# A change to a kernel

A Trainium2 kernel in raw Bass. Each change is traced through the code before it is run; then its result is given, and at the end why.

## The inputs

From the reference program:

~~~python
D_MODEL = 1024
BATCH = 1
SEQ = 512
DEPTH = 1
CHUNK = 64
N_META = 16
EPS = 1e-6
POOL_GROUPS = 4
POOL_WINDOWS = (2, 4, 8, 16)
POOL_WIDTH = D_MODEL // 4
POOL_GDIM = POOL_WIDTH // POOL_GROUPS
CONV_WIDTH = D_MODEL // 4
CONV_KSIZE = 31
FOX_HEADS = 8
FOX_HEAD_DIM = 64
FOX_WIDTH = FOX_HEADS * FOX_HEAD_DIM
Q_BLOCK = 128
N_BRANCH = 3
IN_SPLITS = (POOL_WIDTH, CONV_WIDTH, CONV_WIDTH, FOX_WIDTH, FOX_WIDTH, FOX_WIDTH, FOX_HEADS, N_BRANCH * D_MODEL)
N_IN = sum(IN_SPLITS)
N_GROUPS = 4
EXPERTS_PER_GROUP = 4
N_EXPERTS = N_GROUPS * EXPERTS_PER_GROUP
TOP_K = 2
EXPERT_HIDDEN = D_MODEL // 4
DEPTH_2 = 2
HEAD_DIM = 64
N_HEADS = D_MODEL // HEAD_DIM
A_KV_HEADS = 4
CMP_BLOCK = 32
CMP_STRIDE = 16
CMP_HIDDEN = 256
SEL_BLOCK = 64
N_SELECT = 16
WINDOW_A = 512
QUERY_BLOCK = 128
B_KV_HEADS = 2
WINDOW_B = 128
N_A_LAYERS = max(1, DEPTH_2 // 2)
D_FF = 2816
CONV_WIDTH_2 = 3
ROPE_THETA = 10000.0
NEG = -1e30
FORCE = 1e6
A_IN_COLS = sum(A_SPLIT)
def setup_inputs(seed=0):
    out = dict(first_inputs(seed))
    for name, value in second_inputs(seed + 1).items():
        if name != "x":
            out[name + "_2"] = value
    return out
def setup_inputs(seed=0):
    import zlib
    import numpy as np
    out = dict(_drawn_inputs(seed))
    spreads = {}
    factors = {'pool_b': 4.098,
     'conv_b': 4.715,
     'conv_ln_g': 3.561,
     'conv_ln_b': 4.772,
     'router_g_b': 3.297,
     'router_e_b': 8.0,
     'norm_attn_2': 7.506,
     'norm_ffn_2': 2.764,
     'kv_norm_2': 8.0,
     'b_sinks_2': 20.997,
     'ffn_conv_b_2': 2.81,
     'final_norm_2': 8.075}
    for name, (base, spread) in spreads.items():
        noise = np.random.default_rng([zlib.crc32(name.encode()), seed]).standard_normal(out[name].shape)
        drawn = base * np.exp(spread * noise) if base else spread * noise
        out[name] = jnp.asarray(drawn.astype(out[name].dtype))
    for name, factor in factors.items():
        out[name] = (out[name] * factor).astype(out[name].dtype)
    return out
~~~

## The kernel

This version passes the check below. Parts that the changes do not touch are left out, as marked.

~~~python
from contextlib import ExitStack
import numpy as np
import concourse.bass as bass
from concourse import mybir
F32 = mybir.dt.float32
F32R = mybir.dt.float32r
ALU = mybir.AluOpType
ACT = mybir.ActivationFunctionType
AX = mybir.AxisListType.X
P = 128
D = 1024
C = D // P
SEQ, META = 512, 16
T1, T2 = SEQ + META, SEQ
HALF = T1 // 2
QT = SEQ // P
HD = 64
EPS = 1e-6
NEG = -1e30
KC = 8
# ... lines 21 to 24 left out
N_EXP, EXP_HID = 16, 256
NH, A_G, B_G = 16, 4, 2
CMP_B, CMP_S, CMP_HID = 32, 16, 256
NC = SEQ // CMP_S - CMP_B // CMP_S + 1
# ... lines 29 to 37 left out
U = {}
N_UNITS = 0
for _name, _count in PARTS:
    U[_name] = N_UNITS
    N_UNITS += _count
RAW, SPLIT = 4, 2
# ... lines 44 to 64 left out
R = {}
N_RES = 0
for _name, _count in STAGES:
    R[_name] = N_RES
    N_RES += _count
HEAD = 4
PAIRS = 4
# ... lines 72 to 79 left out
FOX_ITEMS = [(half, t) for half in range(2) for t in range(QT + 1)]
NSA_ITEMS = [(half, t, b) for half in range(2) for t in range(QT) for b in range(3)]
SWA_ITEMS = [(half, t) for half in range(2) for t in range(QT)]
ITEMS = {"fox": FOX_ITEMS, "nsa0": NSA_ITEMS, "nsa1": NSA_ITEMS, "swa": SWA_ITEMS}
CHUNKS = {"fox": 4, "nsa0": 4, "nsa1": 4, "swa": 8}
DEPTH = {"fox": 3, "nsa0": 4, "nsa1": 4, "swa": 4}
LAG = {"fox": 3, "nsa0": 3, "nsa1": 3, "swa": 3}
FOX_BANK = [0, 1, 2, 3, 0, 2, 3, 0, 1, 2]
FOX_PROBS = [0, 1, 2, 0, 1, 2, 0, 1, 2, 3]
MASKS = {"fox": 1, "nsa0": 1, "nsa1": 1, "swa": 2}
A0, Q0, O0, M0 = {}, {}, {}, {}
# ... lines 91 to 111 left out
S0 = {_name: sum(list(SUMS.values())[:_i]) for _i, _name in enumerate(SUMS)}
ADD0 = {_name: _i * (C - 2) for _i, _name in enumerate(("n2", "nf0", "na1", "nf_1", "nfin"))}
ROPE0 = {"rope2": 1, "k3": 13, "q3": 14}
DONE0 = {"fg": 0, "ln": 1, "router": 3, "ffn0": 4, "ffn1": 4 + FC}
def build(nc, stream, x_in, vecs_in, consts_in, invcnt_in, out):
    with ExitStack() as ctx:
        def sb(name, shape, dt=F32):
            return ctx.enter_context(nc.sbuf_tensor(name, shape, dt))
        def sem(name):
            return ctx.enter_context(nc.semaphore(name))
        arena_at = (nc.sbuf_base + 31) // 32 * 32
        sb("arena", [P, 2 * FC * SEQ])
# ... lines 124 to 126 left out
        raw = sb("raw", [P, RAW, UNIT])
        w_hi = sb("w_hi", [P, SPLIT, UNIT], F32R)
        w_lo = sb("w_lo", [P, SPLIT, UNIT], F32R)
        XH = sb("x_hi", [P, C, T1], F32R)
        XL = sb("x_lo", [P, C, T1], F32R)
        H = sb("resid", [P, C, T1])
        EV = sb("staged", [P, EV_SLOTS, 2 + T1])
        TS = sb("scratch", [P, 3, T1])
        SQ = sb("squares", [P, 2, T1])
        vecs = sb("vecs", [P, N_VEC])
        consts = sb("consts", [P, N_CONST])
        gate48 = sb("gate48", [P, QT, 3 * NH])
# ... lines 139 to 144 stand in the diff
        cursor = [o_bytes]
        def over(name, shape, dt=F32, at=None):
            size = 4
            for s in shape[1:]:
                size *= s
            start = cursor[0] if at is None else at
            if at is None:
                cursor[0] += -(-size // 32) * 32
            assert start + size <= end_bytes, (name, start + size, end_bytes)
            return nc.alloc_sbuf_tensor_at(name, shape, dt, offset=arena_at + start)
        Q1 = over("q1", [P, 4, T1])
        K1 = over("k1", [P, 4, T1])
        V1 = over("v1", [P, QT + 1, FOX_W])
        nf_at = cursor[0]
        NF = over("neg_cum_logf", [P, FOX_H, T1], F32R)
        OT1 = over("o_tok1", [P, QT + 1, FOX_W])
# ... lines 161 to 176 left out
        VSEL = over("v_sel", [P, QT, 2 * P])
        VWIN = over("v_win", [P, QT, 2 * P])
        KCMP = over("k_cmp", [P, 2, 32])
        VCMP = over("v_cmp", [P, A_G, HD])
        HIDC = over("cmp_hidden", [P, 2, A_G * NC])
# ... lines 182 to 187 left out
        BLKH = over("cmp_blocks_hi", [P, CMP_B // 2, A_G * NC], F32R, at=q2_at)
        BLKL = over("cmp_blocks_lo", [P, CMP_B // 2, A_G * NC], F32R, at=q2_at + CMP_B // 2 * A_G * NC * 4)
# ... lines 190 to 194 left out
        PS = ctx.enter_context(nc.psum_tensor("psum", [P, 8, 512], F32))
# ... lines 196 to 221 left out
        rope_ready = sem("rope_ready")
        q_staged = sem("q_staged")
        zeros_written = sem("zeros_written")
        rows_moved = sem("rows_moved")
        masked = sem("masked")
        sum_inverted = sem("sum_inverted")
        weigh_ready = sem("weigh_ready")
        s_done = sem("s_done")
# ... lines 230 to 232 left out
        pt_ready = sem("pt_ready")
        o_done = sem("o_done")
        o_ready = sem("o_ready")
        def const(name, width=None, rows=P, start=0):
            a = C0[name] + start
            return consts[0:rows, a:a + (width if width else dict(CONSTS)[name])]
        def vec(name, i=0):
            return vecs[:, V0[name] + i:V0[name] + i + 1]
# ... lines 241 to 245 left out
        def staged(e, width, shift=2):
# ... lines 247 to 257 left out
        QSTAGE = SQ
        def home(kind, i, n):
            return (i, n) if n >= 0 else (i - 1 if isinstance(i, int) else i + -1, n + len(ITEMS[kind]))
        def exists(kind, i, n):
            return n < len(ITEMS[kind]) and (n >= 0 or not isinstance(i, int) or i > 0)
        def number(kind, i, n, per=1, count=A0):
            return at(i, len(ITEMS[kind]) * per, count[kind] + n * per)
        def chunk_queries(kind, i):
            if kind == "fox":
                return Q1[:, i, :]
            if kind == "swa":
                return Q3[:, i, :]
            return Q2[:, at(i, 1, 4 * int(kind[3])), :]
        def queries(kind, n):
            half, t = ITEMS[kind][n][0:2]
            q0 = P * t if kind != "fox" else META + P * (t - 1) if t else 0
            return QSTAGE[:, half, q0:q0 + P]
        def keys_of(kind, i, n):
            half, t = ITEMS[kind][n][0:2]
            if kind == "fox":
                return K1[:, i, 0:META + P * t], META + P * t
            if kind == "swa":
                first = max(t - 1, 0)
                return K3[:, first * P:(t + 1) * P], P * (t + 1 - first)
            gp, b = int(kind[3]), ITEMS[kind][n][2]
# ... lines 283 to 285 left out
        def key_tiles(kind, n):
            t = ITEMS[kind][n][1]
            if kind == "fox":
                return [(META + P * j, P, P * j, j + 1) for j in range(t)] + [(0, META, None, 0)]
            if kind == "swa":
                first = max(t - 1, 0)
                return [(P * (j - first), P, P * (j - first), j) for j in range(first, t + 1)]
            if ITEMS[kind][n][2] == 0:
                return [(0, NC, 0, 0)]
            return [(P * j, P, P * j, j) for j in range(t + 1)]
        def values(kind, i, n, width, j):
            half = ITEMS[kind][n][0]
            if kind == "fox":
                return V1[0:width, j, bass.ds(at(i, P, half * HD), HD)]
            if kind == "swa":
                return V3[:, j, half * HD:(half + 1) * HD]
            g, b = 2 * int(kind[3]) + half, ITEMS[kind][n][2]
            return VCMP[0:NC, g, :] if b == 0 else (VSEL if b == 1 else VWIN)[:, j, g * HD:(g + 1) * HD]
        def scores(kind, n):
            if kind == "fox":
                return PS[:, 0:4, :].rearrange("p a n -> p (a n)")[:, 512 * FOX_BANK[n]:512 * FOX_BANK[n] + (528 if n % 5 == 4 else 512)]
            return PS[:, n % 4, :]
        def probs(kind, n):
            return EV[:, FOX_PROBS[n] if kind == "fox" else n % 4, 2:2 + T1]
        def turned(n):
            return PS[:, 4 + n % 2, :]
        def outs(kind, n):
            return PS[:, 6 + (n // 3 if kind in ("nsa0", "nsa1") else n) % 2, :]
        def turned_copy(n, rows, col):
            return TS[:, 2, (n % 2) * P:(n % 2) * P + rows] if col is None else TS[:, n % 2, col:col + rows]
        def weights(n):
            return TS[:, 2, (n % 4) * P:(n % 4 + 1) * P]
        def token_tiles1():
            return [(0, 1, 0, META)] + [(META + P * i, 0, P * i, P) for i in range(QT)]
        def turning_order(count):
            order = [(0, False)]
# ... lines 322 to 326 left out
        def _(sp):
# ... lines 328 to 334 left out
            with sp.Fori(1, N_UNITS // RAW) as i:
# ... lines 336 to 341 left out
            for c in range(0, C, 2):
                sp.wait_ge(h_ready, C + c + 2)
                sp.dma_start(out[:, c:c + 2, :], H[:, c:c + 2, META:T1]).then_inc(stored, 16)
            sp.wait_ge(stored, 16 * C // 2)
        @block.gpsimd
        def _(pool):
# ... lines 348 to 354 left out
            def split_unit(slot, n, loads, free):
# ... lines 356 to 358 left out
                pool.tensor_tensor(w_hi[:, slot % SPLIT, :], raw[:, slot, :], vec("one").to_broadcast([P, UNIT]), ALU.mult).then_inc(hi_split, 1)
# ... lines 360 to 371 left out
        def _(pe):
# ... lines 373 to 375 left out
            def three(outs_, slot, k, moving, start, stop):
                for p, (wt, part) in enumerate(((w_hi, 0), (w_hi, 1), (w_lo, 0))):
                    for o, m in zip(outs_, moving):
                        last = pe.matmul(o, wt[:, slot, k * P:(k + 1) * P], m[part], start=start and p == 0, stop=stop and p == 2,
                                         skip_group_check=True)
# ... lines 381 to 387 left out
            def unit(n, slot, r, rslot, t, src, ready=None, chunks=range(KC), first=True, last=True, ends=True):
# ... lines 389 to 392 left out
                for j, k in enumerate(chunks):
# ... lines 394 to 396 left out
                    mm = three(out_of(rslot, t), slot, k, moving_of(hi, lo, t), first and j == 0, last and j == len(chunks) - 1)
                mm.then_inc(unit_used if ends else lin_done, 1)
            def two_units(n, r, t, src, ready):
# ... lines 400 to 402 left out
                for k in range(KC):
                    pe.wait_ge(ready[0], ready[1] + (k + 1))
                    hi, lo = src(k)
                    for u in range(2):
                        mm = three(out_of((r + u) % PAIRS, t), (n + u) % SPLIT, k, moving_of(hi, lo, t), k == 0, k == KC - 1)
                        if k == KC - 1:
                            mm.then_inc(unit_used, 1)
            def x_of(t):
                return lambda k: (XH[:, k, T1 - t:T1], XL[:, k, T1 - t:T1])
            def turn(r, source, t):
                take_pair(r)
                tiles = token_tiles1() if t == T1 else [(P * i, 0, P * i, P) for i in range(QT)]
                for first, bank, col, rows in tiles:
                    mm = pe.transpose(pair(r)[0:rows, bank, col:col + P], source[:, first:first + rows], ident)
                mm.then_inc(lin_done, 1)
# ... lines 418 to 425 left out
            def norm_sum(stage, r, t, chunks=C):
                take_pair(r)
                for c in range(chunks):
                    s = SQ0[stage] + c
                    pe.wait_ge(sq_ready, s + 1)
                    for o, a in ((0, 0), (1, HALF)) if t == T1 else ((0, 0),):
                        w = HALF if t == T1 else T2
                        mm = pe.matmul(pair(r)[:, o, 0:w], const("ones"), SQ[:, s % 2, a:a + w],
                                       start=c == 0, stop=c == chunks - 1, skip_group_check=True)
                    mm.then_inc(sq_used, 1)
            def rotate(e, r, width=T2):
                take_pair(r)
                pe.matmul(pair(r)[:, 0, 0:width], const("rot"), staged(e, width), start=True, stop=True).then_inc(lin_done, 1)
            def rope_chunks(n0, r0, e0, count, src, ready=None):
                for c in range(count + 1):
                    if ready is not None and c < 2:
                        if c == 0:
                            two_units(n0, r0, T2, src, ready)
                    elif c < count:
                        r = r0 + 2 * c - (1 if c else 0)
                        unit(n0 + c, (n0 + c) % SPLIT, r, r % PAIRS, T2, src)
# ... lines 447 to 450 left out
            def attention(kind, results):
                body, depth, lag = len(ITEMS[kind]), DEPTH[kind], LAG[kind]
                nsa = kind in ("nsa0", "nsa1")
                def step(i, n):
                    if exists(kind, i, n):
                        a = number(kind, i, n)
                        q = queries(kind, n)
                        k, keys = keys_of(kind, i, n)
                        if n % (body // 2) == 0:
                            pe.wait_ge(q_staged, at(i, 2, 2 * Q0[kind] + 1 + n // (body // 2)))
                        if exists(kind, i, n - depth):
                            pe.wait_ge(p_ready, a + (1 - depth))
                        for c in range(0, keys, 512):
                            w = min(512, keys - c)
                            mm = pe.matmul(scores(kind, n)[:, c:c + w], q, k[:, c:c + w], start=True, stop=kind != "fox",
                                           skip_group_check=kind == "fox")
                            if kind == "fox":
                                mm = pe.matmul(scores(kind, n)[:, c:c + w], ones2[:, :], NF[0:2, at(i, 2, ITEMS[kind][n][0]), c:c + w],
                                               start=False, stop=True, skip_group_check=True)
                        mm.then_inc(s_done, 1)
                    if exists(kind, i, n - lag):
# ... lines 472 to 484 stand in the diff
                            by = weights(m)
                        for col, width, dst, _ in key_tiles(kind, m):
                            o = outs(kind, m)[0:width, P:2 * P] if dst is None else turned(m)[0:width, dst:dst + P]
# ... lines 488 to 508 stand in the diff
                    step(0, n)
                with pe.Fori(1, CHUNKS[kind]) as i:
                    for n in range(body):
                        step(i, n)
                for n in range(body, body + lag + 1):
                    step(CHUNKS[kind] - 1, n)
                pe.wait_ge(o_ready, O0[kind] + CHUNKS[kind] * body // (3 if nsa else 1))
            def turn_outputs(r0, count, ot, t):
                for c in range(count):
                    take_pair(r0 + c)
                    if t == T1:
                        pe.transpose(pair(r0 + c)[:, 1, 0:META], ot[0:META, 0, c * P:(c + 1) * P], ident[0:META, 0:META])
                    for i in range(QT):
                        mm = pe.transpose(pair(r0 + c)[:, 0, i * P:(i + 1) * P], ot[:, i + (t == T1), c * P:(c + 1) * P], ident)
                    mm.then_inc(lin_done, 1)
            def residual(name, t, src, ready):
                n0, r0 = U[name], R[name]
                two_units(n0, r0, t, src, ready)
                for c in range(2, C):
                    unit(n0 + c, (n0 + c) % SPLIT, r0 + c, (r0 + c) % PAIRS, t, src)
            def gathered_sum(stage, t):
                take_pair(R[stage])
                for x in range(2):
# ... lines 532 to 535 left out
                    for o, a in ((0, 0), (1, HALF)) if t == T1 else ((0, 0),):
                        w = HALF if t == T1 else T2
                        mm = pe.matmul(pair(R[stage])[:, o, 0:w], const("ones"), SQ[:, x, a:a + w],
                                       start=x == 0, stop=x == 1, skip_group_check=True)
                    mm.then_inc(sq_used, 1)
# ... lines 541 to 565 left out
            for c in range(2):
# ... lines 567 to 569 left out
                for o in range(2):
                    mm = pe.matmul(pair(r)[:, o, 0:HALF], const("poolw", P, start=c * P), TS[:, c, o * HALF:(o + 1) * HALF],
                                   start=True, stop=True)
                mm.then_inc(lin_done, 1)
            token_units(U["v1"], R["v1"], 4, T1, x_of(T1), 4)
            take_pair(R["ln"])
            for c in range(2):
                pe.wait_ge(dve_ready, 3 + c)
                for o in range(2):
                    mm = pe.matmul(pair(R["ln"])[:, o, 0:HALF], const("ones"), sig[:, c, o * HALF:(o + 1) * HALF],
                                   start=c == 0, stop=c == 1, skip_group_check=True)
            mm.then_inc(lin_done, 1)
# ... lines 582 to 610 left out
            for i, (first, bank, col, rows) in enumerate(token_tiles1()):
                mm = pe.transpose(pair(R["combT"])[0:N_EXP, bank, col:col + rows], route[0:rows, 11, i, :], ident[0:rows, 0:rows])
            mm.then_inc(lin_done, 1)
            pe.wait_ge(lin_free, R["combT"] + 1)
            for e in range(N_EXP):
                r = R["cb"] + e
                take_pair(r)
                for o in range(2):
                    mm = pe.matmul(pair(r)[:, o, 0:HALF], ident[0:N_EXP, e:e + 1].to_broadcast([N_EXP, P]),
                                   SQ[0:N_EXP, 0, o * HALF:(o + 1) * HALF], start=True, stop=True)
                mm.then_inc(lin_done, 1)
# ... lines 622 to 638 left out
            for kv in range(2):
                pe.wait_ge(dve_ready, 8 + kv)
                r = R["cmp"] + 3 * kv
                for m in range(2):
                    take_pair(r + m)
                    for part in range(2):
                        n = U["cmp"] + 4 * kv + 2 * m + part
                        pe.wait_ge(split_ready, n + 1)
                        for k in range(KC):
                            b = part * KC + k
                            mm = three([pair(r + m)[:, 0, 0:A_G * NC]], n % SPLIT, k, [(BLKH[:, b, :], BLKL[:, b, :])],
                                       part == 0 and k == 0, part == 1 and k == KC - 1)
                        mm.then_inc(unit_used, 1)
                take_pair(r + 2)
                pe.wait_ge(lin_free, r + 2)
                if kv == 0:
                    for gp in range(2):
                        for odd in range(2):
                            g = 2 * gp + odd
                            for j in range(2):
                                mm = pe.matmul(pair(r + 2)[:, 0, gp * NC:(gp + 1) * NC], const("w2k", P, start=(2 * j + odd) * P),
                                               HIDC[:, j, g * NC:(g + 1) * NC], start=odd == 0 and j == 0, stop=odd == 1 and j == 1)
                else:
                    for g in range(A_G):
                        for j in range(2):
                            mm = pe.matmul(pair(r + 2)[0:NC, 0, g * HD:(g + 1) * HD], HIDC[:, j, g * NC:(g + 1) * NC],
                                           const("w2v", HD, start=j * HD), start=j == 0, stop=j == 1)
                mm.then_inc(lin_done, 1)
            rotate(E0["cmp"], R["cmp"] + 6, 2 * NC)
            rope_chunks(U["ks"], R["rope2"], E0["rope2"], 12, x_of(T2))
            pe.wait_ge(rope_ready, ROPE0["k3"])
# ... lines 670 to 684 left out
            pe.wait_ge(rope_ready, ROPE0["k3"] + 9)
# ... lines 686 to 692 left out
        def _(act):
            def by_unit(n):
                act.wait_ge(unit_used, n + 1)
            def alone(l):
                act.wait_ge(lin_done, l + 1)
            def result(rslot, t):
                return PS[:, 2 * rslot:2 * rslot + 2, 0:HALF] if t == T1 else PS[:, 2 * rslot, :]
            def shaped(ap, t):
                return halves(ap) if t == T1 else ap
            def evacuate(rslot, dst, t, func=ACT.Copy, **more):
                act.activation(shaped(dst, t), result(rslot, t), func, **more).then_inc(lin_free, 1)
            def stage(rslot, e, eslot, t, func=ACT.Copy, back=EV_SLOTS - 1, **more):
                if not isinstance(e, int) or e - back > 0:
                    act.wait_ge(ev_used, e - back)
                evacuate(rslot, EV[:, eslot, 2:2 + t], t, func, **more)
            def squares(stage_, src, ready, count=C):
                for c in range(count):
                    s = SQ0[stage_] + c
                    if ready is not None:
                        act.wait_ge(ready[0], ready[1] + c + 1)
                    if s >= 2:
                        act.wait_ge(sq_used, S0[stage_] + c - 1)
                    ap = src(c)
# ... lines 716 to 721 stand in the diff
                   .then_inc(lin_free, 1)
            def high_parts(count0, t, hi):
                for c in range(C):
                    act.wait_ge(y_ready, count0 + c + 1)
                    act.activation(hi(c), TS[:, c % 2, 0:t], ACT.Copy).then_inc(hi_ready, 1)
            def x_hi(t):
                return lambda c: XH[:, c, T1 - t:T1]
            def token_results(n0, r0, l0, count, t, spare0, keep):
                for x, (c, turned_) in enumerate(turning_order(count)):
                    if turned_:
                        alone(l0 + c)
                        keep(c, pair(r0 + x))
                    else:
                        by_unit(n0 + c)
# ... lines 736 to 752 stand in the diff
                        keys = keys_of(kind, c, m)[1]
                        act.wait_ge(max_ready, a + 1)
                        if exists(kind, i, n - 1 - depth):
                            act.wait_ge(t_done, a + (1 - depth))
                        act.activation(probs(kind, m)[:, 0:keys + extra], scores(kind, m)[:, 0:keys + extra], ACT.Exp,
                                       bias=stat[:, 0, m:m + 1], accum_out=stat[:, 1, m:m + 1]).then_inc(p_ready, 1)
                    if exists(kind, i, n - lag):
                        a = number(kind, i, n - lag)
                        _, m = home(kind, i, n - lag)
                        act.wait_ge(t_done, a + 1)
                        if exists(kind, i, n - lag - 2):
                            act.wait_ge(o_done, a + -1)
                        tiles = key_tiles(kind, m)
                        if tiles[-1][2] is None:
                            cp = act.activation(turned_copy(m, P, None)[0:META, :], outs(kind, m)[0:META, P:2 * P], ACT.Copy)
                            tiles = tiles[:-1]
                        if tiles:
# ... lines 770 to 786 stand in the diff
                    alone(L0[stage_] + c)
                    if e >= EV_SLOTS:
                        act.wait_ge(ev_used, e - (EV_SLOTS - 1))
                    if t == T1:
                        act.activation(staged(e, META), pair(r)[:, 1, 0:META], ACT.Copy)
                    act.activation(staged(e, T2, 2 + t - T2), pair(r)[:, 0, :], ACT.Copy).then_inc(lin_free, 1)
            def residual(name, t, norm, units=1):
                root_table()
                for c in range(C):
                    by_unit(U[name] + units * c + units - 1)
# ... lines 797 to 801 left out
            def ffn(layer):
                n0, r0, e0 = U[f"ffn{layer}_in"], R[f"ffn{layer}_in"], E0[f"ffn{layer}_in"]
                with act.Fori(0, FC // 2) as i:
                    for j in range(2):
                        for m in (2 * j, 2 * j + 1):
                            by_unit(n0 + i * 4 + m)
# ... lines 808 to 844 left out
            by_unit(U["fg"])
            act.activation(halves(staged(0, T1)[0:FOX_H, :]), pair(r + 6)[0:FOX_H, :, 0:HALF], ACT.Identity,
                           bias=vec("bforget")[0:FOX_H, :]).then_inc(lin_free, 1)
# ... lines 848 to 850 left out
            act.activation(staged(3, T1)[0:FOX_H, :], staged(1, T1)[0:FOX_H, :], ACT.Exp, scale=-1.0).then_inc(act_step, 1)
            act.wait_ge(act_step, 2)
            act.activation(staged(1, T1)[0:FOX_H, :], staged(3, T1)[0:FOX_H, :], ACT.Ln, bias=vec("one")[0:FOX_H, :])\
               .then_inc(act_done, 1)
            for c in range(4):
                by_unit(U["q1"] + c)
                evacuate((r + 7 + c) % PAIRS, Q1[:, c, :], T1, scale=SCALE)
            for c in range(2):
                alone(L0["pool"] + c)
                evacuate((R["pool"] + c) % PAIRS, apad[:, c, 16:16 + T1], T1, ACT.Identity, bias=vec("pool_b", c))
            def keep_v1(c, ps):
                act.activation(V1[0:META, 0, c * P:(c + 1) * P], ps[0:META, 1, 0:P], ACT.Copy)
                act.activation(V1[:, 1:QT + 1, c * P:(c + 1) * P], ps[:, 0, :].rearrange("p (i n) -> p i n", i=QT), ACT.Copy)\
                   .then_inc(lin_free, 1)
            token_results(U["v1"], R["v1"], L0["v1"], 4, T1, 4, keep_v1)
            alone(L0["ln"])
            evacuate(R["ln"] % PAIRS, TS[:, 2, :], T1, scale=-1.0 / CONV_W)
            squares("ln", lambda c: sig[:, c, :], (act_asked, 0), 2)
            by_unit(U["k1"])
            evacuate(R["k1a"] % PAIRS, K1[:, 0, :], T1)
            root("ln", R["lnv"], T1, CONV_W)
            by_unit(U["k1"] + 1)
            evacuate(R["k1b"] % PAIRS, K1[:, 1, :], T1)
# ... lines 874 to 886 stand in the diff
                n, r, e = U["merge"], R["merge"], E0["merge"]
                for j in range(12):
                    m, k = j // 6, j % 6
                    if k in (3, 4):
                        alone(L0["merge"] + i * 4 + 2 * m + k - 3)
                    else:
                        by_unit(n + i * 8 + 4 * m + min(k, 3))
                    stage((r + j) % PAIRS, e + i * 12 + j, (e + j) % EV_SLOTS, T1, ACT.Sigmoid if k < 3 else ACT.Copy)
# ... lines 895 to 897 left out
            by_unit(U["router"])
            evacuate(R["router"] % PAIRS, spare(0, T1), T1)
            def stage_expert(i, j, rslot):
                by_unit(U["moe"] + i * 24 + j)
                e = E0["moe"]
                stage(rslot, e + i * 24 + j, (e + j) % EV_SLOTS, T1, ACT.Silu if j < 16 and j % 2 == 0 else ACT.Copy)
            stage_expert(0, 0, R["moe_a"] % PAIRS)
            alone(L0["routerT"])
            r = R["routerT"]
            for slot, a, w in ((0, 0, N_GRP), (1, N_GRP, N_EXP)):
                act.activation(route[0:META, slot, 0, 0:w], pair(r)[0:META, 1, a:a + w], ACT.Copy)
                cp = act.activation(route[:, slot, 1:QT + 1, 0:w],
                                    pair(r)[:, 0, :].rearrange("p (i n) -> p i n", i=QT)[:, :, a:a + w], ACT.Copy)
            cp.then_inc(lin_free, 1)
            stage_expert(0, 1, R["moe_b"] % PAIRS)
            act.wait_ge(act_asked, 5)
            act.activation(route[:, 4, :, 0:8], route[:, 3, :, 0:8], ACT.Exp).then_inc(act_done, 1)
# ... lines 915 to 919 left out
            act.activation(SQ[0:N_EXP, 0, META:T1], pair(r)[0:N_EXP, 0, :], ACT.Copy).then_inc(lin_free, 1)
# ... lines 921 to 934 left out
            for c in range(4):
                r = R["kcvc"] + c
                by_unit(U["kc"] + c)
                act.activation(EO[:, c, :, :], pair(r)[:, 0, :].rearrange("p (n a) -> p a n", a=2), ACT.Copy).then_inc(lin_free, 1)
            act.wait_ge(lin_free, R["kcvc"] + 4)
            for par in range(2):
                for g2 in range(2):
                    act.dma_start(PAIR[par * HD:(par + 1) * HD, :, g2, :], EO[g2 * HD:(g2 + 1) * HD, :, par, :])\
                       .then_inc(pairs_moved, 16)
            def keep_tok2(c, ps):
                tiles = ps[:, 0, :].rearrange("p (i n) -> p i n", i=QT)
                if c == 0:
                    act.activation(gate48[:, :, :], tiles[:, :, 0:3 * NH], ACT.Sigmoid).then_inc(lin_free, 1)
                else:
                    v, half = (VSEL, VWIN)[(c - 1) // 2], (c - 1) % 2
                    act.activation(v[:, :, half * P:(half + 1) * P], tiles, ACT.Copy).then_inc(lin_free, 1)
            token_results(U["gl"], R["tok2"], L0["tok2"], 5, T2, 0, keep_tok2)
            for kv in range(2):
                r = R["cmp"] + 3 * kv
                for m in range(2):
                    by_unit(U["cmp"] + 4 * kv + 2 * m + 1)
                    act.activation(HIDC[:, m, :], pair(r + m)[:, 0, 0:A_G * NC], ACT.Gelu_apprx_tanh).then_inc(lin_free, 1)
                alone(L0["cmp"] + kv)
                if kv == 0:
                    act.wait_ge(ev_used, E0["cmp"])
                    act.activation(staged(E0["cmp"], 2 * NC), pair(r + 2)[:, 0, 0:2 * NC], ACT.Copy).then_inc(lin_free, 1)
                else:
                    act.activation(VCMP[0:NC, :, :], pair(r + 2)[0:NC, 0, 0:A_G * HD].rearrange("p (g d) -> p g d", g=A_G), ACT.Copy)\
                       .then_inc(lin_free, 1)
# ... lines 964 to 970 stand in the diff
            root("nf0", R["nf0"], T2, D)
            high_parts(X0["nf0"], T2, x_hi(T2))
            ffn(0)
            root("na1", R["na1"], T2, D)
            high_parts(X0["kv"], T2, lambda c: o_hi(c, T2))
            high_parts(X0["na1"], T2, x_hi(T2))
            r, e = R["kv3"], E0["k3"]
            by_unit(U["k3"])
            stage(r % PAIRS, e, e % EV_SLOTS, T2, back=0)
            by_unit(U["v3"])
            evacuate((r + 1) % PAIRS, Q3[:, 7, :], T2)
            alone(L0["k3"])
            stage((r + 2) % PAIRS, e + 1, (e + 1) % EV_SLOTS, T2, back=1)
# ... lines 984 to 989 stand in the diff
            root("nf_1", R["nf_1"], T2, D)
            high_parts(X0["nf_1"], T2, x_hi(T2))
            ffn(1)
            root("nfin", R["nfin"], T2, D)
        @block.vector
        def _(dve):
            steps = [0]
# ... lines 997 to 1000 left out
            def parts(src, hi, lo):
                then(dve.tensor_copy(hi, src))
                return dve.tensor_tensor(lo, src, hi.bitcast(F32), ALU.subtract)
# ... lines 1004 to 1006 left out
            def normed(gain, count0, t, hi, lo, used):
                if used:
                    dve.wait_ge(unit_used, used)
                for c in range(C + 1):
                    if c < C:
                        if count0 + c >= 2:
                            dve.wait_ge(x_ready, count0 + c - 1)
                        dve.scalar_tensor_tensor(out=TS[:, c % 2, 0:t], in0=H[:, c, T1 - t:T1], scalar=vec(gain, c), in1=TS[:, 2, 0:t],
# ... lines 1015 to 1018 left out
            def normed_in_place(gain, root_):
                for c in range(C):
                    dve.scalar_tensor_tensor(out=H[:, c, META:T1], in0=H[:, c, META:T1], scalar=vec(gain, c), in1=root_,
# ... lines 1022 to 1031 left out
                    dve.tensor_tensor(SQ[:, 0, 0:t], SQ[:, 0, 0:t], SQ[:, 1, 0:t], ALU.add).then_inc(sq_added, 1)
                for c in range(C):
                    dve.wait_ge(lin_free, R[name] + c + 1)
                    h = H[:, c, T1 - t:T1]
                    dve.tensor_tensor(h, h, staged(E0[name] + c, t), ALU.add).then_inc(ev_used, 1)
                    if c >= 2:
                        add_squares(c - 1)
            def attention(kind):
# ... lines 1040 to 1048 stand in the diff
                        if nsa and m % 3 == 2:
                            dve.wait_ge(o_done, a + 1)
                            g = 2 * int(kind[3]) + half
                            dve.tensor_scalar(OT2[:, t, bass.ds(at(c, HD, g * 4 * HD), HD)], o, vec("one"), None, ALU.mult).then_inc(o_ready, 1)
                        if not nsa:
                            dve.wait_ge(o_done, a + 1)
                            dve.wait_ge(sum_inverted, a + 1)
                            ot, stride, base = (OT1, P, half * HD) if kind == "fox" else (OT3, HD, half * 8 * HD)
                            dve.tensor_scalar(ot[0:rows, t, bass.ds(at(c, stride, base), HD)], o, stat[0:rows, 2, m:m + 1], None, ALU.mult)\
                               .then_inc(o_ready, 1)
                    if exists(kind, i, n):
                        a = number(kind, i, n)
                        half, t = ITEMS[kind][n][0:2]
                        keys = keys_of(kind, i, n)[1]
                        s = scores(kind, n)
                        width = META if kind == "fox" and t == 0 else P
                        own = s[:, keys - width:keys]
                        dve.wait_ge(s_done, a + 1)
                        if kind == "fox":
                            dve.tensor_tensor(own, own, const("causal", width), ALU.add).then_inc(masked, 1)
                        elif kind == "swa":
                            dve.tensor_tensor(s[:, 0:keys], s[:, 0:keys], const("causal") if t == 0 else const("band"), ALU.add)\
                               .then_inc(masked, 1)
                            dve.tensor_copy(s[:, keys:keys + 1], vecs[:, bass.ds(at(i, 1, V0["sink"] + half * 8), 1)]).then_inc(masked, 1)
                        elif ITEMS[kind][n][2] == 0:
# ... lines 1074 to 1076 left out
                    if exists(kind, i, n - 2):
                        a = number(kind, i, n - 2)
                        c, m = home(kind, i, n - 2)
                        dve.wait_ge(p_ready, a + 1)
                        dve.reciprocal(stat[:, 2, m:m + 1], stat[:, 1, m:m + 1]).then_inc(sum_inverted, 1)
                    if exists(kind, i, n):
                        per = MASKS[kind]
                        dve.wait_ge(masked, number(kind, i, n, per, M0) + per)
                        seen = keys + (kind == "swa")
                        dve.tensor_reduce(stat[:, 0, n:n + 1], s[:, 0:seen], AX, ALU.max, negate=True).then_inc(max_ready, 1)
                    if nsa and exists(kind, i, n - 2):
                        a = number(kind, i, n - 2)
                        c, m = home(kind, i, n - 2)
                        half, t, b = ITEMS[kind][m]
                        dve.wait_ge(sum_inverted, a + 1)
                        if exists(kind, i, n - 2 - 4):
                            dve.wait_ge(t_done, a + -3)
                        gate = gate48[:, t, bass.ds(at(c, 3, (2 * int(kind[3]) + half) * 12 + b), 1)]
                        dve.tensor_scalar(weights(m), ident, stat[:, 2, m:m + 1], gate, ALU.mult, ALU.mult).then_inc(weigh_ready, 1)
                for n in range(body):
                    step(0, n)
# ... lines 1098 to 1104 stand in the diff
                dve.memset(QSTAGE[0:HD, 1, :], 0.0).then_inc(zeros_written, 1)
            def feature_parts(stage_, count, t, first):
                for c in range(count):
                    dve.wait_ge(lin_free, R[stage_] + c + 1)
                    parts(staged(E0[stage_] + c, t), o_hi(first + c, t), o_lo(first + c, t)).then_inc(ev_used, 1)
            def rotated(stage_, count, dest):
                r0, e0 = R[stage_], E0[stage_]
                for c in range(count):
# ... lines 1113 to 1115 left out
                    if ROPE0[stage_] + c:
                        dve.wait_ge(rope_ready, ROPE0[stage_] + c)
# ... lines 1118 to 1120 left out
                    dve.tensor_tensor(dest(c), TS[:, 0, 0:T2], TS[:, 1, 0:T2], ALU.add).then_inc(rope_ready, 1)
            def ffn(layer):
# ... lines 1123 to 1125 left out
                with dve.Fori(0, FC // 2) as i:
# ... lines 1127 to 1181 left out
            dve.tensor_copy(ones2[:, :], const("ones", rows=2)).then_inc(dve_ready, 1)
# ... lines 1183 to 1311 left out
            dve.tensor_tensor(KCMP[:, :, 0:NC], ta, tb, ALU.add).then_inc(rope_ready, 1)
# ... lines 1313 to 1330 left out
            dve.tensor_tensor(K3[:, :], TS[:, 0, 0:T2], TS[:, 1, 0:T2], ALU.add).then_inc(rope_ready, 1)
# ... lines 1332 to 1340 left out
def units_of(w):
    rows, cols = w.shape
# ... lines 1343 to 1383 left out
def lay_vecs(a):
    def cols(x):
        return np.asarray(x).reshape(-1, P).T
    def rows(x):
# ... lines 1388 to 1405 left out
def lay_consts(a):
    f = np.float32
    rot = np.zeros((P, P), f)
    half = HD // 2
# ... lines 1410 to 1455 left out
~~~

## The check

Each version is built for the chip and then run in the instruction-level simulator with its race detector on. The run must end, and the outputs must be finite and agree with the reference within bounds. A version can fail by a data race, a semaphore race, a deadlock, NaN or inf, wrong values, a read of memory that it has not written, or a refusal by the build. The simulator fills memory that was never written with NaN and refuses most reads of bytes that still belong to an earlier tile. The race detector takes semaphore waits and drains, with what follows from them, as order. Queue order serves between TensorE's matmuls and transposes, except in the row-tile case below; on another engine it does not order a compute instruction's write after an earlier compute instruction's read, whatever the distance. It also counts as data races, when nothing orders them, two engines on one PSUM bank and 32-partition quadrant, reads included; two matmuls from different row tiles of one tiling mode into one bank and quadrant; and two Pool instructions in which different Q7 cores both read or both write the same 16 partitions, the cores being counted from each operand's start partition. A wait on an engine's compute instruction covers its earlier compute instructions. Most reads of SBUF or PSUM bytes last written under another tensor's name are refused, padding included.

## Change 1, to the kernel above

~~~diff
--- before.py
+++ after.py
@@ -139,6 +139,7 @@
         route = sb("route", [P, 12, QT + 1, 16])
         ones2 = sb("ones2", [2, P], F32R)
         one_root = sb("one_root", [P, 1])
+        one_exp = sb("one_exp", [P, 1])
         stat = sb("stat", [P, 3, len(NSA_ITEMS)])
         o_bytes, end_bytes = C * T1 * 4, 2 * FC * SEQ * 4 - C * T1 * 4
         low = FC * SEQ - C * T1
@@ -472,13 +473,8 @@
                         a = number(kind, i, n - lag)
                         _, m = home(kind, i, n - lag)
                         pe.wait_ge(p_ready, a + 1)
-                        alone = kind == "fox" and exists(kind, i, n - lag - 1) and home(kind, i, n - lag - 1)[1] % (QT + 1) == 0
-                        if alone:
-                            pe.wait_ge(pt_ready, a)
-                        elif exists(kind, i, n - lag - 2):
+                        if exists(kind, i, n - lag - 2):
                             pe.wait_ge(pt_ready, a + -1)
-                        if kind == "fox" and exists(kind, i, n - lag - 2):
-                            pe.wait_ge(o_ready, number(kind, i, n - lag - 1, 1, O0))
                         by = ident
                         if nsa:
                             pe.wait_ge(weigh_ready, number(kind, i, n - lag + 1, 1, W0))
@@ -488,21 +484,23 @@
                             e = probs(kind, m)[:, col:col + width]
                             mm = pe.matmul(o, e, by, start=True, stop=True) if nsa else pe.transpose(o, e, by)
                         mm.then_inc(t_done, 1)
-                    if exists(kind, i, n - lag - 1):
+                    if exists(kind, i, n - lag - 1) and not (kind == "fox" and home(kind, i, n - lag - 1)[1] % (QT + 1) == 0):
                         a = number(kind, i, n - lag - 1)
                         c, m = home(kind, i, n - lag - 1)
-                        if not (exists(kind, i, n - lag) and kind == "fox" and m % (QT + 1) == 0):
-                            pe.wait_ge(pt_ready, a + 1)
+                        pe.wait_ge(pt_ready, a + 1)
                         if nsa and m % 3 == 0 and exists(kind, i, n - lag - 1 - 6):
                             pe.wait_ge(o_ready, at(i, body // 3, O0[kind] + (n - lag - 1) // 3 - 1))
-                        if kind == "swa" and exists(kind, i, n - lag - 3):
+                        if not nsa and exists(kind, i, n - lag - 3):
                             pe.wait_ge(o_ready, number(kind, i, n - lag - 2, 1, O0))
-                        tiles = key_tiles(kind, m)
-                        for j, (_, width, src, tile) in enumerate(tiles):
-                            mm = pe.matmul(outs(kind, m)[:, 0:HD], turned_copy(m, P, src)[0:width, :],
-                                           values(kind, c, m, width, tile),
-                                           start=j == 0 and not (nsa and m % 3), stop=j == len(tiles) - 1 and not (nsa and m % 3 < 2),
-                                           skip_group_check=nsa)
+                        def output(m, j, first, last):
+                            _, width, src, tile = key_tiles(kind, m)[j]
+                            return pe.matmul(outs(kind, m)[:, 0:HD], turned_copy(m, P, src)[0:width, :], values(kind, c, m, width, tile),
+                                             start=first, stop=last, skip_group_check=nsa)
+                        tiles = len(key_tiles(kind, m))
+                        for j in range(tiles):
+                            if kind == "fox" and m % (QT + 1) == 1 and j == 1:
+                                output(m - 1, 0, True, True).then_inc(o_done, 1)
+                            mm = output(m, j, j == 0 and not (nsa and m % 3), j == tiles - 1 and not (nsa and m % 3 < 2))
                         mm.then_inc(o_done, 1)
                 pe.wait_ge(lin_free, results)
                 for n in range(body):
@@ -716,6 +714,8 @@
                     act.activation(SQ[:, s % 2, 0:ap.shape[1]], ap, ACT.Square).then_inc(sq_ready, 1)
             def root_table():
                 act.activation(one_root[:, :], vec("one"), ACT.Sqrt)
+            def exp_table():
+                act.activation(one_exp[:, :], vec("one"), ACT.Exp)
             def root(stage_, r, t, width):
                 act.wait_ge(sq_used, S0[stage_] + SUMS[stage_])
                 act.activation(shaped(TS[:, 2, 0:t], t), result(r % PAIRS, t), ACT.Sqrt, bias=vec("eps"), scale=1.0 / width)\
@@ -736,17 +736,24 @@
                         evacuate((r0 + x) % PAIRS, spare(spare0 + c, t), t)
             def h_of(t):
                 return lambda c: H[:, c, T1 - t:T1]
-            def attention(kind):
+            def stage_queries(kind, i, half):
+                body = len(ITEMS[kind])
+                if exists(kind, i, -1) or kind == "nsa1":
+                    act.wait_ge(s_done, number(kind, i, half * body // 2 - body // 2))
+                q = chunk_queries(kind, i)
+                rows = slice(half * HD, (half + 1) * HD)
+                act.activation(QSTAGE[rows, half, 0:q.shape[-1]], q[rows, :], ACT.Copy).then_inc(q_staged, 1)
+            def attention(kind, following=None):
                 body, depth, lag = len(ITEMS[kind]), DEPTH[kind], LAG[kind]
                 extra = 1 if kind == "swa" else 0
+                last = CHUNKS[kind] - 1
                 def step(i, n):
-                    if n in (0, body // 2 - 2):
-                        half = 0 if n == 0 else 1
-                        if exists(kind, i, -1):
-                            act.wait_ge(s_done, number(kind, i, (half + 1) * body // 2 - body))
-                        q = chunk_queries(kind, i)
-                        rows = slice(half * HD, (half + 1) * HD)
-                        act.activation(QSTAGE[rows, half, 0:q.shape[-1]], q[rows, :], ACT.Copy).then_inc(q_staged, 1)
+                    if n == body // 2 - 2:
+                        stage_queries(kind, i, 1)
+                    if n == body // 2 + 1 and not (isinstance(i, int) and i == last):
+                        stage_queries(kind, i + 1, 0)
+                    if n == body // 2 + 1 and isinstance(i, int) and i == last and following:
+                        stage_queries(following, 0, 0)
                     if exists(kind, i, n - 1):
                         a = number(kind, i, n - 1)
                         c, m = home(kind, i, n - 1)
@@ -770,17 +777,13 @@
                             height, wide = tiles[0][1], len(tiles) * P
                             cp = act.activation(turned_copy(m, wide, 0)[0:height, :], turned(m)[0:height, 0:wide], ACT.Copy)
                         cp.then_inc(pt_ready, 1)
-                if kind != "nsa1":
-                    act.wait_ge(zeros_written, {"fox": 2, "nsa0": 4, "swa": 6}[kind])
-                if kind in ("nsa0", "swa"):
-                    act.wait_ge(rope_ready, ROPE0["k3"] if kind == "nsa0" else ROPE0["q3"] + 8)
                 for n in range(body):
                     step(0, n)
-                with act.Fori(1, CHUNKS[kind]) as i:
+                with act.Fori(1, last) as i:
                     for n in range(body):
                         step(i, n)
-                for n in range(body, body + lag + 1):
-                    step(CHUNKS[kind] - 1, n)
+                for n in range(body + lag + 1):
+                    step(last, n)
             def turned_outputs(stage_, count, t):
                 for c in range(count):
                     r, e = R[stage_] + c, E0[stage_] + c
@@ -874,13 +877,16 @@
             for c in range(2):
                 act.wait_ge(act_asked, 3 + c)
                 act.activation(sig[:, c, :], sig[:, c, :], ACT.Silu, bias=vec("ln_b", c)).then_inc(act_done, 1)
-            for c in range(2, 4):
-                by_unit(U["k1"] + c)
-                evacuate((R["k1b"] + c - 1) % PAIRS, K1[:, c, :], T1)
             act.wait_ge(hid_ready, HID0["merge"])
             act.wait_ge(dve_ready, 5)
             for part in range(2):
                 act.dma_start(NF[part:part + 1, :, :].bitcast(F32), staged(part, T1)[0:FOX_H, :]).then_inc(rows_moved, 16)
+            exp_table()
+            act.wait_ge(zeros_written, 2)
+            stage_queries("fox", 0, 0)
+            for c in range(2, 4):
+                by_unit(U["k1"] + c)
+                evacuate((R["k1b"] + c - 1) % PAIRS, K1[:, c, :], T1)
             attention("fox")
             turned_outputs("ot1", 4, T1)
             with act.Fori(0, 4) as i:
@@ -964,7 +970,11 @@
             alone(L0["cmp"] + 2)
             act.activation(staged(E0["cmp"] + 1, 2 * NC), pair(R["cmp"] + 6)[:, 0, 0:2 * NC], ACT.Copy).then_inc(lin_free, 1)
             rope_results("rope2", U["ks"], 12, 4)
-            attention("nsa0")
+            exp_table()
+            act.wait_ge(zeros_written, 4)
+            act.wait_ge(rope_ready, ROPE0["k3"])
+            stage_queries("nsa0", 0, 0)
+            attention("nsa0", "nsa1")
             attention("nsa1")
             turned_outputs("ot2", C, T2)
             residual("wo2", T2, "nf0")
@@ -984,6 +994,10 @@
             alone(L0["v3"])
             act.activation(V3[:, :, :], pair(r + 3)[:, 0, :].rearrange("p (i n) -> p i n", i=QT), ACT.Copy).then_inc(lin_free, 1)
             rope_results("q3", U["q3"], 8, 0)
+            exp_table()
+            act.wait_ge(zeros_written, 6)
+            act.wait_ge(rope_ready, ROPE0["q3"] + 8)
+            stage_queries("swa", 0, 0)
             attention("swa")
             turned_outputs("ot3", C, T2)
             residual("wo3", T2, "nf_1")
@@ -1040,9 +1054,9 @@
                 body, lag = len(ITEMS[kind]), LAG[kind]
                 nsa = kind in ("nsa0", "nsa1")
                 def step(i, n):
-                    if exists(kind, i, n - lag - 2):
-                        a = number(kind, i, n - lag - 2)
-                        c, m = home(kind, i, n - lag - 2)
+                    if exists(kind, i, n - lag - 3):
+                        a = number(kind, i, n - lag - 3)
+                        c, m = home(kind, i, n - lag - 3)
                         half, t = ITEMS[kind][m][0:2]
                         rows = META if kind == "fox" and t == 0 else P
                         o = outs(kind, m)[0:rows, 0:HD]
@@ -1098,7 +1112,7 @@
                 with dve.Fori(1, CHUNKS[kind]) as i:
                     for n in range(body):
                         step(i, n)
-                for n in range(body, body + lag + 2):
+                for n in range(body, body + lag + 3):
                     step(CHUNKS[kind] - 1, n)
             def zero_other_heads():
                 dve.memset(QSTAGE[HD:P, 0, :], 0.0).then_inc(zeros_written, 1)
~~~

### Trace

1. Diff, in order.
 - New SBUF tensor `one_exp` [128,1] F32.
 - PE transposes: the `alone` branch and the fox wait on `o_ready` go; `pt_ready` stays.
 - PE outputs: the fox items with t=0 are skipped in their own step and issued inside the next item's loop. The swa wait on `o_ready` becomes `not nsa`.
 - ACT: `exp_table`, `stage_queries`; first-half queries are staged early (step `body // 2 + 1` of the chunk before), the last chunk is peeled from the Fori, and the `zeros_written`/`rope_ready` waits move to the callers.
 - ACT: the K1 evacuations for c=2,3 move after the `NF` DMAs, and three call sites gain `exp_table` and `stage_queries`.
 - DVE: output reading moves from `n - lag - 2` to `n - lag - 3`, and the tail grows to `lag + 3`.

2. `one_exp`. ACT writes [128,1] from `vec("one")`, as `one_root` is written; nothing reads it back. The added size is 4 bytes a partition before padding. An SBUF operand is legal for ScalarE. Closed.

3. Does `q_staged` keep its order? PE waits for `2 * Q0[kind] + 1 + n // (body // 2)` plus 2 per chunk. ACT now stages (0,0) before the loop, (0,1) at n=3 for fox, (1,0) at n=6, (1,1) at n=3 of chunk 1, and in the last chunk only (3,1). The order 1,2,3,4... is that of the consumers. Staging (1,0) waits `s_done` for `number(1, -5)`, so the ten-item chunk 0 has items 0 to 4 scored: every reader of half 0 is finished. Staging (1,1) at n=3 waits for `number(1, 0)`, so items 5 to 9 are scored. For nsa1 the staging at n=13 of the last nsa0 chunk waits for `number("nsa1", 0, -12)`, which covers its items 0 to 11. These closed by the waits in `stage_queries`.

4. Peeled loops. `act.Fori(1, last)` covers chunks 1 and 2 of fox, then `range(body + lag + 1)` runs chunk 3 with its tail of 4 steps. Earlier it was chunks 1 to 3 and then steps 10 to 13. The same items are handled. Closed.

5. Could the deferred fox output deadlock? Item 0 would have been issued at PE step 4. That step is skipped, and at step 5 (item 1) the order is `output(1, 0)`, then `output(0, 0)` with its `o_done`, then `output(1, 1)` with its `o_done`. Item 1 has two key tiles, so j==1 exists. ACT's copy of item 2 waits `o_done` for a-1, that is item 0. PE step 5 issues the transposes of item 2 first, then waits `pt_ready` 2 (items 0 and 1), which does not need the copy of item 2. DVE reads item 0 at step 6, after `o_done` 1 from PE step 5. PE's `o_ready` wait at step n asks for items up to n-6, which DVE supplies at the head of its step n; the `o_done` for that item came at PE step n-2 or n-1. No cycle among the printed attention waits.

6. The removed fox wait. The old lines were `if kind == "fox" and exists(kind, i, n - lag - 2): pe.wait_ge(o_ready, number(kind, i, n - lag - 1, 1, O0))`. Before the transposes of item m they required DVE to have read outputs up to m-2. Why that matters: every fox item has the key tile `(0, META, None, 0)`, whose transpose goes to `outs(kind, m)[0:width, P:2 * P]`, in bank 6 + m%2, partitions 0 to 15. That is the bank of item m-2, whose output lies in columns 0 to 63. The Trainium skill's PSUM page says that any two different engines on one bank and quadrant collide, disjoint columns and two reads included, so column separation gives no help.

7. Does the wait in the output part replace it? `if not nsa and exists(kind, i, n - lag - 3): pe.wait_ge(o_ready, number(kind, i, n - lag - 2, 1, O0))` stands after the transposes in the step. At step n the transposes are of m=n-3. The latest `o_ready` wait before them is at step n-1 (if not skipped), asking for the value n-6 = m-3, so items up to m-4 only. Item m-2 is not covered.

8. First trips, chunk 0, relative counts.
 - PE step 6: scores of 6, waiting `p_ready` 4; transposes of item 3, waiting `p_ready` 4 and `pt_ready` 2. The transpose of the META tile writes bank 7, partitions 0 to 15. Only then comes `o_ready` 1.
 - DVE's read of item 1 from bank 7, partitions 0 to 127, stands at DVE step 7, after `o_done` 2 (PE step 5).
 Thus PE may write bank 7 while DVE reads it.

9. Is there an indirect order? `p_ready` 4 comes from ACT's Exp of item 3, which waits `max_ready` 4, made at DVE step 3; no output is read there. `pt_ready` 2 comes from ACT's copy of item 1, which waits `t_done`. ACT's waits are on `s_done`, `max_ready`, `t_done` and `o_done`; none is on `o_ready`. DVE step 7 does not wait for the PE transposes of item 3 either. Neither direction is ordered.

10. The ACT side of the same bank. ACT's copy of item 2 reads `outs(2)[0:16, 128:256]` in bank 6 after `t_done` 3 and `o_done` 1. DVE's read of item 0, rows 0 to 15, in bank 6 also starts after `o_done` 1. Nothing orders the two reads, and the check counts reads against reads. PE's `output(0, 0)` against that ACT read is ordered, by `o_done` 1.

11. A middle trip and the last. Item 7 in chunk 1: transposes at PE step 10 (head of the next chunk) follow an `o_ready` wait made at step 9 for relative value 4 (items up to 3), while item 5 sits in bank 7 unread. Item 9 of the last chunk: transposes at step 12, with `o_ready` 6 from step 11, while item 7 may still be under read in bank 7. The gap repeats.

12. Remaining places. swa has no None tile: its transposes go to banks 4 and 5, outputs to 6 and 7, and the `o_ready` wait precedes the outputs. nsa outputs share a bank per three items; at m%3==0 the wait for `(n - lag - 1) // 3 - 1` groups still holds before the bank returns. The moved K1 evacuations depend on what DVE does before `dve_ready` 5, and those lines are left out.

13. Weighing. Staging, deferral and the peeled loop close. The removed `o_ready` wait leaves the fox transposes and ACT copies in banks 6 and 7 unordered with DVE's reads of the item two earlier, on every schedule, since no chain exists. The forecast is a data race of the PSUM bank kind in the first fox chunk.

Verdict before the run: it fails with a data race (chance of passing: 4 in 100).

### Result

The version failed with a data race.

~~~text
PsumBankConflict: PSUM bank conflict (core 0): DVE READ(psum) and the earlier Activation READ(psum) both use PSUM bank 6, partitions 0-31, and nothing orders them: the earlier instruction is Activation instruction #70 and engine DVE is only synchronized with Activation instructions through #68.
Prior Instruction I-9690 : ACT Activation wait:S[o_done]>=1 out=[dt.float32@scratch_set+1056:[[1584, 16], [1, 128]]] in=[dt.float32@psum_set+3200:[[4096, 16], [1, 128]], 0, 1, 0] func=ActivationFunctionType.Copy 
Current Instruction I-12509 : DVE TensorScalarPtr wait:S[sum_inverted]>=1 out=[dt.float32@o_tok1_56_set:[[2560, 16], [1, 64]]] in=[dt.float32@psum_set+3072:[[4096, 16], [1, 64]], dt.float32@stat_set+48:[[72, 16], [1, 1]]] op0=AluOpType.mult reverse0=False op1=AluOpType.bypass reverse1=False apply_transpose=False is_tensor_scalar_addr=False is_scalar_tensor_tensor=False is_tensor_tensor_scan=False negate_second_output=False  update:S[o_ready]++1
~~~

## Trying a fix

Step 10 found it: `Activation` #70 is the item 2 copy from bank 6, and `DVE` I-12509 reads item 0 there. Steps 6 to 9 give the missing `o_ready` wait. Item 0's output now follows item 2's transposes, so a plain restoration deadlocks; that copy needs its own wait.

~~~diff
--- before.py
+++ after.py
@@ -476,4 +476,8 @@
                         if exists(kind, i, n - lag - 2):
                             pe.wait_ge(pt_ready, a + -1)
+                        if kind == "fox" and exists(kind, i, n - lag - 2):
+                            late = 1 if home(kind, i, n - lag - 2)[1] % (QT + 1) == 0 else 0
+                            if not late or exists(kind, i, n - lag - 3):
+                                pe.wait_ge(o_ready, number(kind, i, n - lag - 1 - late, 1, O0))
                         by = ident
                         if nsa:
@@ -770,4 +774,6 @@
                         if exists(kind, i, n - lag - 2):
                             act.wait_ge(o_done, a + -1)
+                            if kind == "fox" and m % (QT + 1) == 2:
+                                act.wait_ge(o_ready, number(kind, i, n - lag - 1, 1, O0))
                         tiles = key_tiles(kind, m)
                         if tiles[-1][2] is None:
~~~

Ordinary transposes again follow DVE's read of item m-2, and ACT's copy inherits that order. For m of 2 or 7, PE waits one count less, since the deferred output follows in that step; ACT then waits for the read itself. DVE reads at the head of its next step, needing neither the blocked transpose nor the blocked copy, so no cycle appears. The risk is a hidden fault in the nsa or swa staging, or in left-out lines. Chance of passing: 77 in 100.

The patched version passed the check.

The run confirms that PE's restored wait and ACT's new one close the race without deadlock, though neither was tested alone and the patched version was not run on a chip. It is a cure. Part of the overlap that deleting PE's wait had opened is given up; staging and deferral stay. The forecast's "PE waits one count less" fails for item 2 of chunk 0, which gets no such wait; its "head of its next step" fails for PE's late waits, whose read is in DVE's step of the same number.

## Why change 1 failed

The Trainium skill's PSUM page decides: two engines' reads of one bank and quadrant collide, disjoint columns included, and colliding readers mostly get wrong data. Before the change, PE waited on `o_ready` before the transposes, and ACT's copy inherited that order through `t_done`. A chip's results would be harmed if the reads overlap in time.

The trace in hindsight. The forecast was right, and step 10 decided it. Steps 6 to 9 reach the deleted wait from the PE side, with item 3's transposes against DVE's read of item 1, a pair that the run did not report and that the patched version orders as well.

Step 11 is false in "an `o_ready` wait made at step 9 for relative value 4 (items up to 3)": step 9 would issue item 5, which 5 % 5 == 0 skips, so the last wait is at step 8, value 3, items up to 2. Its "while item 5 sits in bank 7 unread" is false too: item 5's output is issued at PE step 10, after those transposes, so what DVE may still be reading in bank 7 is item 3.

Step 13 goes too far for the transposes of items 2 and 7. They precede the deferred output of items 0 and 5 on PE, so DVE's wait on `o_done` orders them before its read; only ACT's copy is left unordered there. Step 12 left `dve_ready` 5 to left-out lines.

To carry over. When a semaphore wait is deleted or moved behind a PSUM write, list every engine that touches that bank and 32-partition quadrant, reads included, and check which of them got its order only through that wait.
